# Reordering of the first normalisation/modulation stage, with the two index-query projections accumulated chunk by chunk in PSUM while the modulated activations are produced

A Trainium2 kernel in Tile, reviewed for correctness before it was run.

## The reference

~~~python
import math
import jax, jax.numpy as jnp
from jax import lax
import numpy as np
D_MODEL = 1024
BATCH = 1
SEQ = 1024
DEPTH = 1
N_BRANCH = 4
BRANCH_W = 256
BLOCK_Q = 128
ROPE_THETA = 10000.0
EPS = 1e-6
POS_OFFSET_MAX = 1024
CONV_CH = BRANCH_W
CONV_K = 31
DIFF_VD = 64
DIFF_QK = 32
DIFF_HEADS = BRANCH_W // DIFF_VD
SB_HD = 64
SB_HEADS = BRANCH_W // SB_HD
DSA_HD = 64
DSA_HEADS = BRANCH_W // DSA_HD
IDX_HEADS = 8
IDX_HD = 32
TOPK_MAX = 256
D_FF = 2816
FFN_CONV_K = 3
SPLIT_SIZES = (
    2 * CONV_CH,
    DIFF_HEADS * 2 * DIFF_QK,
    DIFF_HEADS * 2 * DIFF_QK,
    DIFF_HEADS * DIFF_VD,
    SB_HEADS * SB_HD,
    SB_HEADS * SB_HD,
    SB_HEADS * SB_HD,
    DSA_HEADS * DSA_HD,
    DSA_HD,
    DSA_HD,
    IDX_HEADS * IDX_HD,
    IDX_HD,
    IDX_HEADS,
    N_BRANCH * D_MODEL,
)
D_IN = sum(SPLIT_SIZES)
SPLIT_POINTS = tuple(sum(SPLIT_SIZES[: i + 1]) for i in range(len(SPLIT_SIZES) - 1))
kernel_name = "hybrid_gated_four_mixer_block"
def rmsnorm(x, g):
    x32 = x.astype(jnp.float32)
    y = x32 * lax.rsqrt(jnp.mean(x32 * x32, axis=-1, keepdims=True) + EPS)
    return (y * g.astype(jnp.float32)).astype(x.dtype)
def layernorm(x, g, b):
    x32 = x.astype(jnp.float32)
    mu = jnp.mean(x32, axis=-1, keepdims=True)
    xc = x32 - mu
    y = xc * lax.rsqrt(jnp.mean(xc * xc, axis=-1, keepdims=True) + EPS)
    return (y * g.astype(jnp.float32) + b.astype(jnp.float32)).astype(x.dtype)
def rope(x, pos):
    d = x.shape[-1]
    inv_freq = ROPE_THETA ** (-jnp.arange(0, d, 2, dtype=jnp.float32) / d)
    ang = pos.astype(jnp.float32)[..., None] * inv_freq
    ang = ang.reshape(ang.shape[:2] + (1,) * (x.ndim - 3) + ang.shape[-1:])
    cos, sin = jnp.cos(ang), jnp.sin(ang)
    x1, x2 = jnp.split(x.astype(jnp.float32), 2, axis=-1)
    return jnp.concatenate([x1 * cos - x2 * sin, x2 * cos + x1 * sin], axis=-1).astype(x.dtype)
def causal_dwconv(x, w, b):
    k = w.shape[0]
    y = lax.conv_general_dilated(
        x, w[:, None, :].astype(x.dtype), window_strides=(1,), padding=[(k - 1, 0)],
        dimension_numbers=('NWC', 'WIO', 'NWC'), feature_group_count=x.shape[-1])
    return y + b.astype(x.dtype)
def conformer_conv(u, conv_w, conv_b, ln_g, ln_b):
    a, g = jnp.split(u, 2, axis=-1)
    h = a * jax.nn.sigmoid(g)
    h = causal_dwconv(h, conv_w, conv_b)
    h = layernorm(h, ln_g, ln_b)
    return jax.nn.silu(h)
def diff_attention(q, k, v, pos, lam, lam_init, subln_g):
    q = rope(q, pos)
    k = rope(k, pos)
    b, s_len = q.shape[0], q.shape[1]
    scale = DIFF_QK ** -0.5
    outs = []
    for t0 in range(0, s_len, BLOCK_Q):
        t1 = t0 + BLOCK_Q
        s = jnp.einsum('bqhmd,bkhmd->bhmqk', q[:, t0:t1], k[:, :t1]).astype(jnp.float32) * scale
        mask = jnp.arange(t1)[None, :] <= jnp.arange(t0, t1)[:, None]
        p = jax.nn.softmax(jnp.where(mask, s, -jnp.inf), axis=-1)
        a = p[:, :, 0] - lam * p[:, :, 1]
        outs.append(jnp.einsum('bhqk,bkhd->bqhd', a.astype(v.dtype), v[:, :t1]))
    o = jnp.concatenate(outs, axis=1)
    o = rmsnorm(o, subln_g) * (1.0 - lam_init)
    return o.reshape(b, s_len, -1)
def stick_breaking_attention(q, k, v):
    b, s_len = q.shape[0], q.shape[1]
    scale = SB_HD ** -0.5
    outs = []
    for t0 in range(0, s_len, BLOCK_Q):
        t1 = t0 + BLOCK_Q
        z = jnp.einsum('bqhd,bkhd->bhqk', q[:, t0:t1], k[:, :t1]).astype(jnp.float32) * scale
        strict = jnp.arange(t1)[None, :] < jnp.arange(t0, t1)[:, None]
        log_keep = jnp.where(strict, jax.nn.log_sigmoid(-z), 0.0)
        later = lax.cumsum(log_keep, axis=3, reverse=True) - log_keep
        w = jnp.where(strict, jnp.exp(jax.nn.log_sigmoid(z) + later), 0.0)
        outs.append(jnp.einsum('bhqk,bkhd->bqhd', w.astype(v.dtype), v[:, :t1]))
    o = jnp.concatenate(outs, axis=1)
    return o.reshape(b, s_len, -1)
def dsa_attention(q, k, v, qi, ki, wi, pos):
    q = rope(q, pos)
    k = rope(k, pos)
    qi = rope(qi, pos)
    ki = rope(ki, pos)
    b, s_len = q.shape[0], q.shape[1]
    topk = min(TOPK_MAX, s_len // 4)
    wi = wi.astype(jnp.float32) * IDX_HEADS ** -0.5
    scale = DSA_HD ** -0.5
    gather = jax.vmap(lambda arr, idx: arr[idx])
    outs = []
    for t0 in range(0, s_len, BLOCK_Q):
        t1 = t0 + BLOCK_Q
        kl = min(s_len, max(t1, topk))
        qpos = jnp.arange(t0, t1)
        logits = jnp.einsum('bqhd,bkd->bqhk', qi[:, t0:t1], ki[:, :kl]).astype(jnp.float32) * IDX_HD ** -0.5
        score = jnp.einsum('bqhk,bqh->bqk', jax.nn.relu(logits), wi[:, t0:t1])
        score = jnp.where(jnp.arange(kl)[None, None, :] <= qpos[None, :, None], score, -jnp.inf)
        _, idx = lax.top_k(score, topk)
        k_sel = gather(k, idx)
        v_sel = gather(v, idx)
        s = jnp.einsum('bqhd,bqkd->bqhk', q[:, t0:t1], k_sel).astype(jnp.float32) * scale
        valid = (idx <= qpos[None, :, None])[:, :, None, :]
        p = jax.nn.softmax(jnp.where(valid, s, -jnp.inf), axis=-1)
        outs.append(jnp.einsum('bqhk,bqkd->bqhd', p.astype(v.dtype), v_sel))
    o = jnp.concatenate(outs, axis=1)
    return o.reshape(b, s_len, -1)
def hybrid_mixer(h, pos, w_in, conv_w, conv_b, ln_g, ln_b, lam_q1, lam_k1, lam_q2, lam_k2,
                 lam_init, subln_g, w_branch, w_out):
    b, s_len, _ = h.shape
    z = h @ w_in
    (u_a, q_b, k_b, v_b, q_c, k_c, v_c, q_d, k_d, v_d, qi_d, ki_d, wi_d, gates) = jnp.split(
        z, SPLIT_POINTS, axis=-1)
    o_a = conformer_conv(u_a, conv_w, conv_b, ln_g, ln_b)
    f32 = jnp.float32
    lam = (jnp.exp(jnp.sum(lam_q1.astype(f32) * lam_k1.astype(f32)))
           - jnp.exp(jnp.sum(lam_q2.astype(f32) * lam_k2.astype(f32))) + lam_init)
    o_b = diff_attention(q_b.reshape(b, s_len, DIFF_HEADS, 2, DIFF_QK),
                         k_b.reshape(b, s_len, DIFF_HEADS, 2, DIFF_QK),
                         v_b.reshape(b, s_len, DIFF_HEADS, DIFF_VD), pos, lam, lam_init, subln_g)
    o_c = stick_breaking_attention(q_c.reshape(b, s_len, SB_HEADS, SB_HD),
                                   k_c.reshape(b, s_len, SB_HEADS, SB_HD),
                                   v_c.reshape(b, s_len, SB_HEADS, SB_HD))
    o_d = dsa_attention(q_d.reshape(b, s_len, DSA_HEADS, DSA_HD), k_d, v_d,
                        qi_d.reshape(b, s_len, IDX_HEADS, IDX_HD), ki_d, wi_d, pos)
    g = jax.nn.sigmoid(gates.astype(f32)).astype(h.dtype).reshape(b, s_len, N_BRANCH, D_MODEL)
    merged = g[:, :, 0] * (o_a @ w_branch[0])
    for i, o in ((1, o_b), (2, o_c), (3, o_d)):
        merged = merged + g[:, :, i] * (o @ w_branch[i])
    return merged @ w_out
def conv_ffn(h, w_up, conv_w, conv_b, w_down):
    u = causal_dwconv(h @ w_up, conv_w, conv_b)
    gate, val = jnp.split(u, 2, axis=-1)
    return (jax.nn.silu(gate) * val) @ w_down
def setup_inputs(seed: int = 0) -> dict:
    key = jax.random.key(seed)
    ks = jax.random.split(key, 26)
    f32 = jnp.float32
    def nrm(k, shape, scale):
        return jax.random.normal(k, shape, f32) * scale
    x = nrm(ks[0], (BATCH, SEQ, D_MODEL), 1.0)
    c = nrm(ks[1], (BATCH, D_MODEL), 1.0)
    positions = (jnp.arange(SEQ, dtype=jnp.int32)[None, :]
                 + jax.random.randint(ks[2], (BATCH, 1), 0, POS_OFFSET_MAX, dtype=jnp.int32))
    return {
        'x': x,
        'c': c,
        'positions': positions,
        'ada_w': nrm(ks[3], (DEPTH, D_MODEL, 6 * D_MODEL), 0.5 * D_MODEL ** -0.5),
        'ada_b': nrm(ks[4], (DEPTH, 6 * D_MODEL), 0.01),
        'mix_pre_g': 1.0 + nrm(ks[5], (DEPTH, D_MODEL), 0.05),
        'mix_post_g': 1.0 + nrm(ks[6], (DEPTH, D_MODEL), 0.05),
        'ffn_pre_g': 1.0 + nrm(ks[7], (DEPTH, D_MODEL), 0.05),
        'ffn_post_g': 1.0 + nrm(ks[8], (DEPTH, D_MODEL), 0.05),
        'w_in': nrm(ks[9], (DEPTH, D_MODEL, D_IN), D_MODEL ** -0.5),
        'conv_a_w': nrm(ks[10], (DEPTH, CONV_K, CONV_CH), CONV_K ** -0.5),
        'conv_a_b': nrm(ks[11], (DEPTH, CONV_CH), 0.01),
        'conv_a_ln_g': 1.0 + nrm(ks[12], (DEPTH, CONV_CH), 0.05),
        'conv_a_ln_b': nrm(ks[13], (DEPTH, CONV_CH), 0.01),
        'lam_q1': nrm(ks[14], (DEPTH, DIFF_QK), 0.1),
        'lam_k1': nrm(ks[15], (DEPTH, DIFF_QK), 0.1),
        'lam_q2': nrm(ks[16], (DEPTH, DIFF_QK), 0.1),
        'lam_k2': nrm(ks[17], (DEPTH, DIFF_QK), 0.1),
        'diff_subln_g': 1.0 + nrm(ks[18], (DEPTH, DIFF_VD), 0.05),
        'w_branch': nrm(ks[19], (DEPTH, N_BRANCH, BRANCH_W, D_MODEL), BRANCH_W ** -0.5),
        'w_out': nrm(ks[20], (DEPTH, D_MODEL, D_MODEL), D_MODEL ** -0.5),
        'w_up': nrm(ks[21], (DEPTH, D_MODEL, 2 * D_FF), D_MODEL ** -0.5),
        'ffn_conv_w': nrm(ks[22], (DEPTH, FFN_CONV_K, 2 * D_FF), FFN_CONV_K ** -0.5),
        'ffn_conv_b': nrm(ks[23], (DEPTH, 2 * D_FF), 0.01),
        'w_down': nrm(ks[24], (DEPTH, D_FF, D_MODEL), D_FF ** -0.5),
    }
def reference(x, c, positions, ada_w, ada_b, mix_pre_g, mix_post_g, ffn_pre_g, ffn_post_g,
              w_in, conv_a_w, conv_a_b, conv_a_ln_g, conv_a_ln_b, lam_q1, lam_k1, lam_q2, lam_k2,
              diff_subln_g, w_branch, w_out, w_up, ffn_conv_w, ffn_conv_b, w_down):
    c_act = jax.nn.silu(c)
    for l in range(DEPTH):
        lam_init = 0.8 - 0.6 * math.exp(-0.3 * l)
        mod = c_act @ ada_w[l] + ada_b[l]
        sh1, sc1, g1, sh2, sc2, g2 = [m[:, None, :] for m in jnp.split(mod, 6, axis=-1)]
        h = rmsnorm(x, mix_pre_g[l]) * (1.0 + sc1) + sh1
        y = hybrid_mixer(h, positions, w_in[l], conv_a_w[l], conv_a_b[l], conv_a_ln_g[l],
                         conv_a_ln_b[l], lam_q1[l], lam_k1[l], lam_q2[l], lam_k2[l], lam_init,
                         diff_subln_g[l], w_branch[l], w_out[l])
        x = x + g1 * rmsnorm(y, mix_post_g[l])
        h = rmsnorm(x, ffn_pre_g[l]) * (1.0 + sc2) + sh2
        y = conv_ffn(h, w_up[l], ffn_conv_w[l], ffn_conv_b[l], w_down[l])
        x = x + g2 * rmsnorm(y, ffn_post_g[l])
    return x
_drawn_inputs = setup_inputs
def setup_inputs(seed=0):
    import zlib
    import numpy as np
    out = dict(_drawn_inputs(seed))
    spreads = {}
    factors = {'ada_b': 3.397,
     'mix_pre_g': 3.171,
     'mix_post_g': 3.632,
     'ffn_pre_g': 2.908,
     'ffn_post_g': 4.264,
     'conv_a_b': 22.041,
     'conv_a_ln_g': 6.95,
     'conv_a_ln_b': 64.0,
     'lam_q1': 8.0,
     'lam_k1': 8.0,
     'lam_q2': 200.0,
     'lam_k2': 8.0,
     'diff_subln_g': 6.537,
     'ffn_conv_b': 8.0}
    for name, (base, spread) in spreads.items():
        noise = np.random.default_rng([zlib.crc32(name.encode()), seed]).standard_normal(out[name].shape)
        drawn = base * np.exp(spread * noise) if base else spread * noise
        out[name] = __import__('jax').numpy.asarray(drawn.astype(out[name].dtype))
    for name, factor in factors.items():
        out[name] = (out[name] * factor).astype(out[name].dtype)
    return out
~~~

## The kernel before

This version passed the check below.

Parts that the change does not touch are left out, as marked.

~~~python
import math
from contextlib import ExitStack
import numpy as np
import concourse.bass as bass
import concourse.tile as tile
from concourse import mybir
from concourse._compat import with_exitstack
F32 = mybir.dt.float32
F32R = mybir.dt.float32r
BF = mybir.dt.bfloat16
I32 = mybir.dt.int32
U16 = mybir.dt.uint16
I16 = mybir.dt.int16
AF = mybir.ActivationFunctionType
OP = mybir.AluOpType
AX = mybir.AxisListType
PSUM = bass.MemoryType.PSUM
DRAM = bass.MemoryType.DRAM
S = 1024
D = 1024
P = 128
NK = D // P
NT = S // P
DFF = 2816
NF = DFF // P
EPS = 1e-6
TOPK = 256
NEG = -1.0e30
O_UA, O_QB, O_KB, O_VB = 0, 512, 768, 1024
O_QC, O_KC, O_VC = 1280, 1536, 1792
O_QD, O_KD, O_VD, O_QI, O_KI, O_WI, O_G = 2048, 2304, 2368, 2432, 2688, 2720, 2728
def _halves(base, heads, hd):
    h = hd // 2
    lo = [base + j * hd + i for j in range(heads) for i in range(h)]
# ... lines 35 to 56 left out
W_TILES = _w_in_tiles()
W_INDEX = {(n, i): j for j, (n, i, _) in enumerate(W_TILES)}
NW = len(W_TILES)
ADA_BLOCKS = []
# ... lines 61 to 67 left out
PK = {}
# ... lines 69 to 72 left out
for _n, _w in (("c", 8), ("adab", 48), ("p1", 8), ("p2", 8), ("g1", 8), ("g2", 8), ("caw", 62), ("cab", 2),
               ("lng", 2), ("lnb", 2), ("sub", 1), ("fw", 132), ("fb", 44), ("lam", 128),
               ("inv16", 1), ("inv32", 1), ("sgn", 1), ("nb", 6), ("dn", 6), ("nn", 6)):
    PKN = _pk(_n, _w)
V_T = [7, 6, 3, 2]
A_T = [5, 4]
NV = len(V_T)
def kc(t):
    return V_T.index(t) if t in V_T else NV + A_T.index(t)
TWO_PI = 2.0 * math.pi
# ... lines 83 to 85 left out
MAGIC = 12582912.0
@with_exitstack
def tile_hybrid_block(ctx, tc, x, pos, ada, pk, cst, w_in, w_br, w_out, w_up, w_dn, out):
    nc = tc.nc
    def pool(name, bufs, space=None, side=None):
        kw = {} if space is None else {"space": space}
        return tc.tile_pool(name=name, bufs=bufs, side=side, reuse_waits="tile", **kw)
    V, G, A, PE = nc.vector, nc.gpsimd, nc.scalar, nc.tensor
# ... lines 94 to 97 left out
    pkt = fix.tile([P, PKN], F32, name="pkt")
    dma(pkt, pk)
    def pc(name, a=0, b=None):
        o, n = PK[name]
        return pkt[:, o + a:o + (n if b is None else b)]
    ctile = fix.tile([P, 4 * P], F32, name="ctile")
    ident = ctile[:, 0:P]
    blk64 = ctile[:, 3 * P:4 * P]
    identb = fix.tile([P, P], BF, name="identb")
    maskb = fix.tile([P, P], BF, name="maskb")
    maskc = fix.tile([P, P], BF, name="maskc")
    ones = fix.tile([P, P], F32, name="ones")
    V.memset(ones, 1.0)
    zcol = fix.tile([P, 5], F32, name="zcol")
# ... lines 112 to 117 left out
    A1 = fix.tile([P, NK], F32, name="A1")
    B1 = fix.tile([P, NK], F32, name="B1")
    A2 = fix.tile([P, NK], F32, name="A2")
    B2 = fix.tile([P, NK], F32, name="B2")
    neglam = fix.tile([P, 1], F32, name="neglam")
    Gm = fix.tile([P, NK], F32, name="Gm")
    Gf = fix.tile([P, NK], F32, name="Gf")
    qk_s = dram.tile([14, 2 * P, S], F32, name="qk_s")
    v_s = dram.tile([5, P, S], F32, name="v_s")
    ua_s = dram.tile([4, P, S], F32, name="ua_s")
    sg_s = dram.tile([32, P, S], F32, name="sg_s")
    o_s = dram.tile([8, P, S], F32, name="o_s")
    x1_s = dram.tile([NT, P, D], F32, name="x1_s")
    hf_s = dram.tile([P, NK, 512], F32, name="hf_s")
    act_s = dram.tile([NF, P, S], F32, name="act_s")
    grow_s = dram.tile([P, D], F32, name="grow_s")
    QK = {}
# ... lines 135 to 143 left out
    def split_w(src, wpool=None, E=None):
        wpool = wpool or wp
        raw = wr.tile([P, D], F32, name="wraw", tag="w")
        dma(raw, src)
        hi = wpool.tile([P, D], F32R, name="whi", tag="w")
        lo = wpool.tile([P, D], F32R, name="wlo", tag="w")
        A.copy(hi, raw)
        (E or G).tensor_tensor(out=lo, in0=raw, in1=hi.bitcast(F32), op=OP.subtract)
        return hi, lo
    cst_c = fix.tile([P, 8, 32], F32, name="cst_c")
    V.memset(cst_c, 0.0)
    cact = fix.tile([P, 8], F32, name="cact")
    def ada_chunk(m, pool_ps, tag, wr):
        ps = pool_ps.tile([P, 512], F32, name="adaps", tag=tag)
        for g0 in (0, 2):
            pts = []
            for g in (g0, g0 + 1):
                pt = wr.tile([P, D], F32, name="adaw", tag="w")
                dma(pt, ada[m, g])
                pts.append(pt)
            for r in range(2):
                for g in (g0, g0 + 1):
                    PE.matmul(ps[32 * g:32 * g + 32], cst_c[:, 2 * g + r, :],
                              pts[g - g0][:, r * 512:r * 512 + 512],
                              start=(r == 0), stop=(r == 1), tile_position=(0, 32 * g))
        return ps
    def mod_cols(m, ps_pool, tag, epool, etag, wpool):
        ps = ada_chunk(m, ps_pool, tag, wpool)
        e = epool.tile([P, 512], F32, name="adae", tag=etag)
        A.copy(e, ps)
        cp = ps_pool.tile([P, 512], F32, name="adac", tag=tag)
        for b in range(4):
            PE.matmul(cp[:, b:b + 1], e[:, b * P:(b + 1) * P], ones[:, 0:1], start=True, stop=True)
        md = mdp.tile([P, 4], F32, name="md", tag="md")
        if m < 4:
            V.tensor_tensor(out=md, in0=cp[:, 0:4], in1=pc("adab", 4 * m, 4 * m + 4), op=OP.add)
        else:
            A.copy(md, cp[:, 0:4])
            G.tensor_tensor(out=md, in0=md, in1=pc("adab", 4 * m, 4 * m + 4), op=OP.add)
        return md
    def mod_affine(m, Adst, Bdst, gname, *pools):
        md = mod_cols(m, *pools)
        c = slice(2 * (m % 4), 2 * (m % 4) + 2)
        E = V if m < 4 else G
        E.tensor_scalar(out=Adst[:, c], in0=md[:, 0:4:2], scalar1=onec, scalar2=zcol[:, 3:4], op0=OP.add, op1=OP.add)
        E.tensor_tensor(out=Adst[:, c], in0=Adst[:, c], in1=pc(gname, c.start, c.stop), op=OP.mult)
        E.tensor_copy(Bdst[:, c], md[:, 1:4:2])
    def mod_gate(m, dst, gname, *pools):
        md = mod_cols(m, *pools)
        c = slice(4 * (m % 2), 4 * (m % 2) + 4)
        (V if m < 4 else G).tensor_tensor(out=dst[:, c], in0=md, in1=pc(gname, c.start, c.stop), op=OP.mult)
    def spread_row(dst, col, ps_pool, tag, dpool, dtag):
        for j0 in (0, 4):
            ps = ps_pool.tile([P, 512], F32, name="row", tag=tag)
            dg = dpool.tile([P, 4, P], F32, name="diag", tag=dtag)
            for j in range(4):
                V.tensor_scalar(out=dg[:, j, :], in0=ident, scalar1=col[:, j0 + j:j0 + j + 1], scalar2=None,
                                op0=OP.mult)
            PE.matmul(ps, ones, dg.rearrange("p a b -> p (a b)"), start=True, stop=True)
            A.copy(dst[:, j0 * P:j0 * P + 512], ps)
    def rstd_of(ss, sm):
        V.tensor_scalar(out=sm[:, 1:2], in0=ss, scalar1=1.0 / D, scalar2=EPS, op0=OP.mult, op1=OP.add)
# ... lines 206 to 211 left out
    upx = ctx.enter_context(ExitStack())
    pmm = upx.enter_context(pool("pmm", 2, PSUM))
    psx = ExitStack()
    pss = psx.enter_context(pool("pss", 2, PSUM))
    ptt = psx.enter_context(pool("ptt", 2, PSUM))
    NSPILL = 22
    HP = 100000
# ... lines 219 to 221 left out
    with ExitStack() as mix:
# ... lines 223 to 225 left out
        hH = hp.tile([P, NK, S], F32R, name="hH")
        hL = hp.tile([P, NK, S], F32R, name="hL")
        tabctx = ExitStack()
        stp = tabctx.enter_context(pool("stp", 5))
        tabp = tabctx.enter_context(pool("tabp", 1))
        tabs = {}
        with pool("xtp", 1) as xtp, pool("adp", 8) as adp:
            xT = xtp.tile([P, NK, S], F32, name="xT")
            ss = xtp.tile([P, NT], F32, name="ss")
            rs = xtp.tile([P, NT], F32, name="rs")
            xts = []
            for t in range(NT):
                xt = adp.tile([P, D], F32, name="xt", tag="w")
# ... lines 239 to 246 left out
                junk = stp.tile([P, D], F32, name="junk", tag="st")
# ... lines 248 to 253 left out
                for j0 in (0, 4):
                    pt = ptt.tile([P, 4, P], F32, name="xtr", tag="t")
                    for j in range(4):
                        PE.transpose(pt[:, j, :], xt[:, (j0 + j) * P:(j0 + j + 1) * P], ident)
                    dst = xT[:, j0:j0 + 4, t * P:(t + 1) * P]
                    if j0:
                        A.copy(dst, pt)
                    else:
                        V.tensor_copy(dst, pt)
            posi = stp.tile([P, S], I32, name="posi", tag="st")
            dma(posi, dap(pos, 0, [[0, P], [1, S]]))
            for m in range(4):
                mod_affine(m, A1, B1, "g1", pmm, "mm", stp, "st", adp)
                for j in (2 * m, 2 * m + 1):
                    V.tensor_scalar(out=xT[:, j, :], in0=xT[:, j, :], scalar1=A1[:, j:j + 1],
                                    scalar2=B1[:, j:j + 1], op0=OP.mult, op1=OP.add)
                    A.copy(hH[:, j, :], xT[:, j, :])
                    V.tensor_tensor(out=hL[:, j, :], in0=xT[:, j, :], in1=hH[:, j, :].bitcast(F32),
                                    op=OP.subtract)
            posf = stp.tile([P, S], F32, name="posf", tag="st")
            V.tensor_copy(posf, posi)
            for kind in ("inv16", "inv32"):
                ang = stp.tile([P, S], F32, name="ang", tag="st")
                V.tensor_scalar(out=ang, in0=posf, scalar1=pc(kind), scalar2=None, op0=OP.mult)
                kk = stp.tile([P, S], F32, name="kk", tag="st")
                V.tensor_scalar(out=kk, in0=ang, scalar1=float(np.float32(1.0 / TWO_PI)), scalar2=MAGIC,
                                op0=OP.mult, op1=OP.add)
                V.tensor_scalar(out=kk, in0=kk, scalar1=MAGIC, scalar2=None, op0=OP.subtract)
                for c in (_C1, _C2, _C3):
                    V.scalar_tensor_tensor(out=ang, in0=kk, scalar=-float(c), in1=ang,
# ... lines 284 to 286 left out
                sn = tabp.tile([P, S], F32, name="sin" + kind)
                cs = tabp.tile([P, S], F32, name="cos" + kind)
                A.activation(sn, ang, AF.Sin, scale=pc("sgn"))
                A.activation(cs, ang, AF.Abs)
                A.activation(cs, cs, AF.Sin, bias=halfpi, scale=-1.0)
                tabs[kind] = (cs, sn)
        lamt = fix.tile([P, 32], F32, name="lamt")
        lams = fix.tile([P, 2], F32, name="lams")
# ... lines 295 to 299 left out
        lam_init = 0.8 - 0.6 * math.exp(-0.3 * 0)
        V.tensor_tensor(out=neglam, in0=lams[:, 1:2], in1=lams[:, 0:1], op=OP.subtract)
        V.tensor_scalar(out=neglam, in0=neglam, scalar1=lam_init, scalar2=None, op0=OP.subtract)
        def proj(name, i, consume):
            hi, lo = split_w(w_in[W_INDEX[(name, i)]])
            for hf in range(2):
                ps = pmm.tile([P, 512], F32, name="mm", tag="mm")
                n = 0
                cs = slice(hf * 512, hf * 512 + 512)
                for k in range(NK):
                    ks = slice(k * P, (k + 1) * P)
                    for a, b in ((hi, hH), (hi, hL), (lo, hH)):
                        PE.matmul(ps, a[:, ks], b[:, k, cs], start=(n == 0), stop=(n == 3 * NK - 1))
                        n += 1
                consume(hf, cs, ps)
        def store_hl(name, i, hi, lo, nh, rows_, halves):
            base = qkslot(name, i) * 2 * P * S
            for pcx, tl in ((0, hi), (1, lo)):
                tb = tl.bitcast(F32)
                for j in range(nh):
                    row = base + (2 * j + pcx) * rows_ * S
                    if halves:
                        h = rows_ // 2
                        for f in range(2):
                            dma(dap(qk_s, row + f * h * S, [[S, h], [1, S]]), tb[(f * nh + j) * h:(f * nh + j + 1) * h])
                    else:
                        dma(dap(qk_s, row, [[S, rows_], [1, S]]), tb[j * rows_:(j + 1) * rows_])
# ... lines 327 to 329 left out
        def rope_tile(name, i, kind, nh, hd, scale=None, E=G):
            cs_t, sn_t = tabs[kind]
            r = stp.tile([P, S], F32, name="r", tag="st")
            sw = stp.tile([P, S], F32, name="sw", tag="st")
            hi = stp.tile([P, S], F32R, name="rhi", tag="st")
            lo = sw.bitcast(F32R)
            def consume(hf, cs, ps):
                sc = 1.0 if scale is None else scale
                A.activation(sw[0:64, cs], ps[64:128], AF.Copy, scale=sc)
                A.activation(sw[64:128, cs], ps[0:64], AF.Copy, scale=sc)
                if E is V:
                    V.tensor_tensor(out=r[:, cs], in0=ps, in1=cs_t[:, cs], op=OP.mult)
                else:
                    A.activation(r[:, cs], ps, AF.Copy, scale=sc)
                    E.tensor_tensor(out=r[:, cs], in0=r[:, cs], in1=cs_t[:, cs], op=OP.mult)
                E.tensor_tensor(out=sw[:, cs], in0=sw[:, cs], in1=sn_t[:, cs], op=OP.mult)
                E.tensor_tensor(out=r[:, cs], in0=r[:, cs], in1=sw[:, cs], op=OP.add)
                A.copy(hi[:, cs], r[:, cs])
                E.tensor_tensor(out=lo[:, cs], in0=r[:, cs], in1=hi[:, cs].bitcast(F32), op=OP.subtract)
            proj(name, i, consume)
            store_hl(name, i, hi, lo, nh, hd, True)
        wiT = hp.tile([P, NT, 8], F32, name="wiT")
        vd = hp.tile([P, NT, 64], F32, name="vd")
        def small_tile(name, kind, extra, E):
            cs_t, sn_t = tabs[kind]
            r = stp.tile([P, S], F32, name="r", tag="st")
            sw = stp.tile([P, S], F32, name="sw", tag="st")
            hi = stp.tile([P, S], F32R, name="rhi", tag="st")
            lo = sw.bitcast(F32R)
            def consume(hf, cs, ps):
                A.copy(sw[0:32, cs], ps[32:64])
                A.copy(sw[32:64, cs], ps[0:32])
                A.copy(sw[64:128, cs], ps[64:128])
                if E is V:
                    V.tensor_tensor(out=r[0:64, cs], in0=ps[0:64], in1=cs_t[0:64, cs], op=OP.mult)
                else:
                    A.copy(r[0:64, cs], ps[0:64])
                    E.tensor_tensor(out=r[0:64, cs], in0=r[0:64, cs], in1=cs_t[0:64, cs], op=OP.mult)
                if extra is not None:
                    A.copy(r[64:96, cs], ps[0:32])
                E.tensor_tensor(out=sw[0:64, cs], in0=sw[0:64, cs], in1=sn_t[0:64, cs], op=OP.mult)
                E.tensor_tensor(out=r[0:32, cs], in0=r[0:32, cs], in1=sw[0:32, cs], op=OP.add)
                E.tensor_tensor(out=r[32:64, cs], in0=r[32:64, cs], in1=sw[32:64, cs], op=OP.subtract)
                A.copy(hi[0:64, cs], r[0:64, cs])
                E.tensor_tensor(out=lo[0:64, cs], in0=r[0:64, cs], in1=hi[0:64, cs].bitcast(F32),
                                op=OP.subtract)
            proj(name, 0, consume)
            return r, sw, hi, lo
        for i in range(2):
            rope_tile("qi", i, "inv16", 4, 32, E=V)
        r, sw, hi, lo = small_tile("ki", "inv16", 1, V)
        base = qkslot("ki", 0) * 2 * P * S
        for pcx, tl in ((0, hi), (1, lo)):
            for f in range(2):
                dma(dap(qk_s, base + (pcx * 32 + f * 16) * S, [[S, 16], [1, S]]),
                    tl.bitcast(F32)[32 * f:32 * f + 16])
        pw = ptt.tile([P, NT, 32], F32, name="pw", tag="t")
        for t in range(NT):
            PE.transpose(pw[:, t, :], r[64:96, t * P:(t + 1) * P], ident[64:96, 64:96])
        V.tensor_scalar(out=wiT, in0=pw[:, :, 16:24], scalar1=8.0 ** -0.5, scalar2=None, op0=OP.mult)
        NB = NT - 2
        off = [0]
        for t in range(2, NT):
            off.append(off[-1] + (t + 1) * P)
        NTOT = off[-1]
        def scores(ps, n, stacks, msk):
            for c0 in range(0, n, 512):
                c1 = min(n, c0 + 512)
                last = msk is not None and c1 == n
                for si, (a, b) in enumerate(stacks):
                    PE.matmul(ps[:, c0:c1], a, b[:, c0:c1], start=(si == 0),
                              stop=(si == len(stacks) - 1 and not last))
                if last:
                    PE.matmul(ps[:, n - P:n], identb, msk, start=False, stop=True)
        def transposes(src, t, dst, engs):
            for g0 in range(0, t + 1, 4):
                g1 = min(t + 1, g0 + 4)
                ps = ptt.tile([P, 4, P], F32, name="tr", tag="t")
                for g in range(g0, g1):
                    PE.transpose(ps[:, g - g0, :], src[:, g * P:(g + 1) * P], ident)
                e = engs[(g0 // 4) % len(engs)]
                if e is A:
                    A.copy(dst[:, g0:g1, :], ps[:, 0:g1 - g0, :])
                else:
                    e.tensor_copy(dst[:, g0:g1, :], ps[:, 0:g1 - g0, :])
        def attend(av, t, vals, aTs):
            for kt in range(t + 1):
                for hh in range(2):
                    PE.matmul(av[64 * hh:64 * hh + 64, :], vals[hh](kt), aTs[hh][:, kt, :],
                              start=(kt == 0), stop=(kt == t), tile_position=(0, 64 * hh))
        with pool("scp", 1) as scp, ExitStack() as scx:
            score = scp.tile([P, NTOT], F32, name="score")
            sct = lambda t: score[:, off[t - 2]:off[t - 1]]
            with pool("iqk", 4) as iqk, pool("itm", 3) as itm:
                hi_pri.enter_context(tc.high_priority(HP))
                kis = iqk.tile([P, S], F32R, name="kis", tag="qk")
# ... lines 426 to 428 left out
                for h in range(8):
                    qs = iqk.tile([P, S], F32R, name="qis", tag="qk")
                    b0 = (qkslot("qi", h // 4) * 2 * P + (h % 4) * 64) * S
                    load_rows(qs.bitcast(F32), b0, 64, 2)
                    for t in range(2, NT):
                        n = (t + 1) * P
                        ps = pss.tile([P, S], F32, name="sc", tag="s")
                        scores(ps, n, [(qs[:, t * P:(t + 1) * P], kis)], None)
                        tmp = itm.tile([P, S], F32, name="rl", tag="rl")
                        A.activation(tmp[:, :n], ps[:, :n], AF.Relu, scale=32.0 ** -0.5)
                        if h == 0:
                            V.tensor_scalar(out=sct(t), in0=tmp[:, :n], scalar1=wiT[:, t, h:h + 1],
# ... lines 441 to 448 left out
            def plain_tile(name, i, dst, func=AF.Copy, pool=None):
                o = (pool or stp).tile([P, S], F32, name="pl", tag="st")
                def consume(hf, cs, ps):
                    A.activation(o[:, cs], ps, func)
                proj(name, i, consume)
                dma(dst, o)
            def hl_tile(name, i, scale):
                hi = stp.tile([P, S], F32R, name="chi", tag="st")
                zf = stp.tile([P, S], F32, name="czf", tag="st")
                lo = zf.bitcast(F32R)
                def consume(hf, cs, ps):
                    A.activation(hi[:, cs], ps, AF.Copy, scale=scale)
                    A.activation(zf[:, cs], ps, AF.Copy, scale=scale)
                    G.tensor_tensor(out=lo[:, cs], in0=zf[:, cs], in1=hi[:, cs].bitcast(F32), op=OP.subtract)
                proj(name, i, consume)
                store_hl(name, i, hi, lo, 2, 64, False)
            gq = [(br, c) for br in range(4) for c in range(NK)]
            def gate_tile():
                br, c = gq.pop(0)
                def consume(hf, cs, ps):
                    o = gtp.tile([P, 512], F32, name="gt", tag="g")
                    A.copy(o, ps)
                    dma(sg_s[br * NK + c][:, cs], o)
                proj("g", br * NK + c, consume)
            adx = ExitStack()
            adq = adx.enter_context(pool("adq", 4, side="right"))
            if True:
                aq = (ptt, "t", adq, "w", adq)
                plain = [("vc", i, v_s[i], AF.Copy) for i in range(2)] + \
                    [("vb", i, v_s[2 + i], AF.Copy) for i in range(2)] + \
                    [("ua", i, ua_s[i], AF.Sigmoid if i >= 2 else AF.Copy) for i in range(4)]
                for m, (name, i, dst, func) in enumerate(plain, 4):
                    plain_tile(name, i, dst, func)
                    if m < 8:
                        mod_affine(m, A2, B2, "g2", *aq)
                    elif m < 10:
                        mod_gate(m, Gm, "p1", *aq)
                    else:
                        mod_gate(m, Gf, "p2", *aq)
            r, sw, hi, lo = small_tile("kdvd", "inv32", None, G)
            base = qkslot("kdvd", 0) * 2 * P * S
            for pcx, tl in ((0, hi), (1, lo)):
                dma(dap(qk_s, base + pcx * 64 * S, [[S, 64], [1, S]]), tl.bitcast(F32)[0:64])
            pw = ptt.tile([P, NT, 64], F32, name="pw", tag="t")
            for t in range(NT):
                PE.transpose(pw[:, t, :], sw[64:128, t * P:(t + 1) * P], ident[64:128, 64:128])
            V.tensor_copy(vd, pw)
            for i in range(2):
                rope_tile("qd", i, "inv32", 2, 64, scale=0.125)
            for i in range(2):
                hl_tile("qc", i, 0.125)
                hl_tile("kc", i, 1.0)
            for i in range(2):
                rope_tile("qb", i, "inv16", 4, 32)
                rope_tile("kb", i, "inv16", 4, 32)
            dqk = scx.enter_context(pool("dqk", 5))
            with pool("rad", 1) as rad, pool("radj", 1) as radj, pool("rada", 1) as rada:
                key = rad.tile([P, NTOT], BF, name="key")
                keyt = lambda t: key[:, off[t - 2]:off[t - 1]]
                cnt = rad.tile([P, NB], F32, name="cnt")
                ge = rad.tile([P, NB], F32, name="ge")
                sg_ = rad.tile([P, NB], F32, name="sg_")
                kreq = rad.tile([P, NB], F32, name="kreq")
                Ti = rad.tile([P, 2, NB], I32, name="Ti")
                T1 = rad.tile([P, NB], F32, name="T1")
                T2 = rad.tile([P, NB], F32, name="T2")
                cf = rad.tile([P, NB], F32, name="cf")
                Tx = rad.tile([P, NB], F32, name="Tx")
                Bn = rad.tile([P, NB], F32, name="Bn")
                kq = rad.tile([P, NB], F32, name="kq")
                sgs = rad.tile([P, NB], F32, name="sgs")
                sgn = rad.tile([P, NB], F32, name="sgn")
                def count(dst, src, t, scal, op):
                    j = radj.tile([P, S], BF, name="junkb", tag="j")
# ... lines 523 to 526 left out
                def search_v(T, dt, bits):
                    v = slice(0, NV)
                    V.memset(T[:, v], 0.0)
                    for b in range(bits - 1, -1, -1):
# ... lines 531 to 536 left out
                def search_a(T, dt, bits):
                    a = slice(NV, NB)
                    V.memset(Bn[:, a], 0.5 - float(1 << (bits - 1)))
                    V.tensor_tensor(out=kq[:, a], in0=pc("nn", NV), in1=kreq[:, a], op=OP.subtract)
                    V.tensor_tensor(out=kq[:, a], in0=kq[:, a], in1=kreq[:, a], op=OP.subtract)
                    for b in range(bits - 1, -1, -1):
                        for t in A_T:
                            k = slice(kc(t), kc(t) + 1)
                            n = (t + 1) * P
                            j = rada.tile([P, S], BF, name="junka", tag="j")
                            A.activation(j[:, :n], keyt(t).bitcast(dt), AF.Sign, bias=Bn[:, k], accum_out=sgs[:, k])
                            A.activation(sgn[:, k], sgs[:, k], AF.Sign, bias=kq[:, k])
                            A.activation(Bn[:, k], sgn[:, k], AF.Identity, bias=Bn[:, k],
                                         scale=-0.5 * float(1 << b))
                    A.activation(T[:, a], Bn[:, a], AF.Copy, scale=-1.0)
                for t in range(2, NT):
                    count(cnt, sct(t), t, 0.0, OP.is_ge)
# ... lines 554 to 563 left out
                for t in A_T + V_T:
                    count(cnt, keyt(t).bitcast(I16), t, T1[:, kc(t):kc(t) + 1], OP.is_gt)
                    e = radj.tile([P, S], BF, name="eqb", tag="j")
# ... lines 567 to 570 left out
                    V.tensor_tensor(out=keyt(t).bitcast(U16), in0=score.bitcast(U16)[:, 2 * c:2 * off[t - 1]:2],
                                    in1=e[:, :n], op=OP.mult)
                V.tensor_tensor(out=kreq, in0=kreq, in1=cnt, op=OP.subtract)
                search_a(T2, U16, 16)
                search_v(T2, U16, 16)
# ... lines 576 to 592 left out
            with pool("dp", 4) as dp, \
                    pool("da", 3) as da, pool("dot", 1) as dot, pool("ds", 8) as dsm:
                tc.keep_in_program_order(A.preload_act_table_set("natural_log_exp_and_others"))
                kds = dqk.tile([P, S], F32R, name="kds", tag="qk")
                b0 = qkslot("kdvd", 0) * 2 * P * S
                dma(kds.bitcast(F32), dap(qk_s, b0, [[S, P], [1, S]]))
                for pr in range(2):
                    qs = []
                    for hh in range(2):
                        for pcx in range(2):
                            q = dqk.tile([P, S], F32R, name="qds", tag="qk")
# ... lines 604 to 606 left out
                    oT = dot.tile([P, S], F32, name="oT", tag="o")
                    for t in range(NT - 1, -1, -1):
# ... lines 609 to 611 left out
                        for hh in range(2):
                            ps = pss.tile([P, S], F32, name="sc", tag="s")
                            st2 = [(qs[2 * hh][:, tb], kds), (qs[2 * hh + 1][:, tb], kds)]
                            p_ = dp.tile([P, S], F32, name="pd", tag="p")
                            sm = dsm.tile([P, 4], F32, name="sm", tag="sm")
# ... lines 617 to 631 left out
                            aT = da.tile([P, NT, P], F32, name="aT", tag="aT")
                            transposes(p_, t, aT, (A,))
                            aTs.append(aT)
                        av = ptt.tile([P, P], F32, name="av", tag="t")
# ... lines 636 to 643 left out
        hpads = [cc.tile([P, 30 + S], F32, name=f"hpad{i}") for i in range(2)]
        def load_v(pool, base):
            v = pool.tile([P, NT, 256], F32, name="vtok", tag="v")
            for i in range(2):
                vt = stp.tile([P, S], F32, name="vt", tag="st")
                dma(vt, v_s[base + i])
                for g0 in (0, 4):
                    ps = ptt.tile([P, 4, P], F32, name="tr", tag="t")
# ... lines 652 to 655 left out
        with pool("cqk", 6) as cqk, pool("cv", 1) as cv, \
                pool("cp", 6) as cp, pool("ca", 4) as ca:
            vv = load_v(cv, 0)
            for pr in range(2):
                ks, qs = [], []
                for hh in range(2):
                    k = cqk.tile([P, S], F32R, name="kcs", tag="qk")
# ... lines 663 to 665 left out
                    for pcx in range(2):
                        q = cqk.tile([P, S], F32R, name="qcs", tag="qk")
# ... lines 668 to 670 left out
                oT = stp.tile([P, S], F32, name="oT", tag="st")
                for t in range(NT):
# ... lines 673 to 675 left out
                    for hh in range(2):
                        ps = pss.tile([P, S], F32, name="sc", tag="s")
                        scores(ps, n, [(qs[2 * hh][:, tb], ks[hh]), (qs[2 * hh + 1][:, tb], ks[hh])], maskc)
                        l_ = cp.tile([P, S], F32, name="l_", tag="p")
                        r_ = cp.tile([P, S], F32, name="r_", tag="p")
# ... lines 681 to 690 left out
                        aT = ca.tile([P, NT, P], F32, name="aT", tag="aT")
                        transposes(r_, t, aT, (V, A))
                        aTs.append(aT)
                    av = ptt.tile([P, P], F32, name="av", tag="t")
# ... lines 695 to 698 left out
        with pool("bqk", 8) as bqk, pool("bv", 1) as bv, \
# ... lines 700 to 702 left out
            for pr in range(2):
                st = {}
                for hh in range(2):
                    for m in range(2):
                        mp = 4 * pr + 2 * hh + m
                        for nm in ("qb", "kb"):
                            tl = bqk.tile([P, S], F32R, name=nm + "s", tag="qk")
# ... lines 710 to 716 left out
                oT = stp.tile([P, S], F32, name="oT", tag="st")
                for t in range(NT):
# ... lines 719 to 721 left out
                    for hh in range(2):
                        sm = bsm.tile([P, 8], F32, name="smb", tag="sm")
                        pp = []
                        for m in range(2):
                            ps = pss.tile([P, S], F32, name="sc", tag="s")
                            scores(ps, n, [(st[hh, m, "qb"][:, tb], st[hh, m, "kb"])], maskb)
                            p_ = bp.tile([P, S], F32, name="pb", tag="p")
# ... lines 729 to 740 left out
                        aT = ba.tile([P, NT, P], F32, name="aT", tag="aT")
                        transposes(pp[0], t, aT, (A, V))
                        aTs.append(aT)
                    av = ptt.tile([P, P], F32, name="av", tag="t")
# ... lines 745 to 747 left out
                sq = bp.tile([P, S], F32, name="sq", tag="p")
                A.activation(sq, oT, AF.Square)
                for hf in range(2):
                    cs = slice(hf * 512, hf * 512 + 512)
                    ms = ptt.tile([P, 512], F32, name="ms", tag="t")
# ... lines 753 to 762 left out
        rst = cc.tile([P, S], F32, name="rst")
        for i in range(2):
            hpad = hpads[i]
            hc = cc.tile([P, S], F32, name=f"hc{i}")
# ... lines 767 to 778 left out
        for hf in range(2):
            cs = slice(hf * 512, hf * 512 + 512)
            mu = ptt.tile([P, 512], F32, name="mu", tag="t")
# ... lines 782 to 787 left out
            va = ptt.tile([P, 512], F32, name="va", tag="t")
# ... lines 789 to 800 left out
        accs = [accp.tile([P, S], F32, name=f"macc{c}") for c in range(NK)]
        with pool("sgp", 3, side="right") as sgp:
            for bi, br in enumerate((3, 2, 1, 0)):
# ... lines 804 to 811 left out
                for c in range(NK):
                    sg = sgp.tile([P, S], F32, name="sgl", tag="w")
# ... lines 814 to 819 left out
                    ps = pss.tile([P, S], F32, name="brp", tag="s")
# ... lines 821 to 834 left out
    def split_blk(wpool, r, E):
        b = wpool.tile([P, 2, 512], F32R, name="wblk", tag="w")
# ... lines 837 to 839 left out
    def load_up(j, rp):
        r1 = rp.tile([P, D], F32, name="wr1", tag="w")
        r2 = rp.tile([P, D], F32, name="wr2", tag="w")
# ... lines 843 to 845 left out
    def product(j, a, b):
# ... lines 847 to 849 left out
        ps = pmm.tile([P, 512], F32, name="ups", tag="mm") if bk < 2 else \
            px.tile([P, 512], F32, name="ups", tag=f"u{bk}")
# ... lines 852 to 861 left out
    with pool("mg", 2) as mgp, pool("sms", 8) as sms, wox:
        wo = {}
        def load_wo(hf, kp, wpool, E):
            wo[hf, kp] = tuple(v.rearrange("p (a b) -> p a b", a=2) for v in split_w(w_out[hf, kp], wpool, E))
        mH = [(mgp if hf else big).tile([P, NK, 512], F32R, name="mhi", tag="b") for hf in range(2)]
        mL = [(mgp if hf else big).tile([P, NK, 512], F32R, name="mlo", tag="b") for hf in range(2)]
# ... lines 868 to 876 left out
        with pool("tmp", 7, side="right") as tmp, pool("grp", 1, side="right") as grp:
            for kp in range(4):
                load_wo(1, kp, obp, V if kp % 2 else G)
            grow0 = grp.tile([P, D], F32, name="grow0")
            spread_row(grow0, Gm, ptt, "t", tmp, "t")
            grow1 = tmp.tile([P, D], F32, name="grow1s", tag="t")
            spread_row(grow1, Gf, ptt, "t", tmp, "t")
            dma(grow_s, grow1)
            for t in range(NT):
# ... lines 886 to 890 left out
                xt = tmp.tile([P, D], F32, name="xt2", tag="t")
                dma(xt, x[tb, :])
                ps = pss.tile([P, D], F32, name="yps", tag="s")
# ... lines 894 to 906 left out
                sm = sms.tile([P, 8], F32, name="sm2", tag="sm")
                jk = tmp.tile([P, D], F32, name="jk", tag="t")
# ... lines 909 to 913 left out
                sm2 = sms.tile([P, 8], F32, name="sm3", tag="sm")
# ... lines 915 to 917 left out
                if t == 0:
                    h2H = big.tile([P, NK, 512], F32R, name="h2h", tag="b")
                    h2L = big.tile([P, NK, 512], F32R, name="h2l", tag="b")
                if t == NT // 2:
                    f1 = big.tile([P, NK, 512], F32, name="hf1", tag="b")
                    f0 = big.tile([P, NK, 512], F32, name="hf0", tag="b")
                    dma(f0, hf_s)
                hf32 = f1[:, :, tl] if half else jk.rearrange("p (a b) -> p a b", b=P)
                for j0 in (0, 4):
                    pt = ptt.tile([P, 4, P], F32, name="h2t", tag="t")
# ... lines 928 to 937 left out
                else:
                    k0, k1 = slice(0, 4), slice(4, 8)
                    a0, a1 = f0, f1
                    E = V if t == NT - 1 else G
# ... lines 942 to 945 left out
    with pool("tb", 4) as tb_, pool("wsp", 1) as wsp, pool("wb", 6) as wb, pool("wr2", 2) as wr2, pool("pt", 5) as ptp:
        p1s, p2s = {}, {}
        def prep(j, r1, r2, w, E):
            sf = wsp.tile([P, 3, 512], F32, name="wsum", tag="s")
# ... lines 950 to 960 left out
        def first(j, ps=None):
            ps = ps or product(j, "a11", "b11")
            p1s[j] = ptp.tile([P, 512], F32, name="p1", tag="p")
# ... lines 964 to 973 left out
        th = {b: tb_.tile([P, 8, 512], F32R, name="th", tag="t") for b in ("t2", "t1", "t4", "b22")}
# ... lines 975 to 980 left out
        for k in range(4):
            t2 = ptp.tile([P, 512], F32, name="t2", tag="p")
# ... lines 983 to 991 left out
        th["t3"] = big.tile([P, 8, 512], F32R, name="th3", tag="b")
        for k in range(4):
            split_t("t3", k, f1[:, k])
        ub = big.tile([P, 4, S], F32, name="ub", tag="b")
# ... lines 996 to 1016 left out
        def early(i, j):
            b = wb.tile([P, 2, 512], F32R, name="wblk", tag="w")
# ... lines 1019 to 1023 left out
        for j in range(NF):
# ... lines 1025 to 1028 left out
            else:
                ae = wsp.tile([P, 3, 512], F32, name="acte", tag="s")
                eops = [early(i, f) for i, f in enumerate((0, 1))]
            p1 = p1s.pop(j)
            u2, u4, u3 = (ptp.tile([P, 512], F32, name=nm, tag="p") for nm in ("u2", "u4", "u3"))
# ... lines 1034 to 1048 left out
        CH = [[0, 1]] + [list(range(j, j + 4)) for j in range(2, 14, 4)] + [list(range(14, 18)), list(range(18, NF))]
        upx.close()
        pd = ctx.enter_context(pool("pd", 4, PSUM))
        yps = [pd.tile([P, D], F32, name="dps", tag="d") for t in range(4)]
# ... lines 1053 to 1063 left out
    with pool("wdn", 20) as wdn, pool("adn", 20) as adn, pool("adr", 4) as adr, pool("dt", 5) as dtp, pool("grq", 1) as grq, \
            pool("sme", 8) as sme:
        def acts(j, half, rp, hp_, tag):
            raw = rp.tile([P, 512], F32, name="actw", tag=tag)
            dma(raw, act_s[j][:, half * 512:half * 512 + 512])
            hi = hp_.tile([P, 512], F32R, name="acth", tag=tag)
            lo = hp_.tile([P, 512], F32R, name="actl", tag=tag)
# ... lines 1071 to 1073 left out
        grow1 = grq.tile([P, D], F32, name="grow1")
        dma(grow1, grow_s)
        for half in range(2):
            for ci, ch in enumerate(CH):
# ... lines 1078 to 1080 left out
                if ci == 0:
                    yps = [pd.tile([P, D], F32, name="dps", tag="d") for t in range(4)]
                for t in range(4):
# ... lines 1084 to 1090 left out
                    sm = sme.tile([P, 8], F32, name="sm4", tag="sm")
                    jk = dtp.tile([P, D], F32, name="jk2", tag="u")
                    yg = dtp.tile([P, D], F32, name="yg", tag="u")
                    x1 = dtp.tile([P, D], F32, name="x1l", tag="u")
# ... lines 1095 to 1156 left out
def build(nc, arrays):
    import concourse.tile as _tile
    args = {n: nc.dram_tensor("in_" + n, a.shape, mybir.dt.from_np(a.dtype), kind="ExternalInput").ap()
            for n, a in arrays.items()}
    o = nc.dram_tensor("out_y", (S, D), F32, kind="ExternalOutput").ap()
# ... lines 1162 to 1173 left out
~~~

## The change

The rotary sine and cosine tables are built first, and the modulation of the mixer input moves after them. As each 128-row chunk of the modulated input becomes available in its high and low parts, the matmuls of both "qi" projections for that chunk are issued at once, accumulating into two full-width PSUM tiles. TensorE then works while the modulation weights are still arriving, and `rope_tile` gets a `done` argument so it can consume the finished PSUM tile instead of calling `proj`.

~~~diff
--- before.py
+++ after.py
@@ -261,16 +261,8 @@
                     else:
                         V.tensor_copy(dst, pt)
             posi = stp.tile([P, S], I32, name="posi", tag="st")
             dma(posi, dap(pos, 0, [[0, P], [1, S]]))
-            for m in range(4):
-                mod_affine(m, A1, B1, "g1", pmm, "mm", stp, "st", adp)
-                for j in (2 * m, 2 * m + 1):
-                    V.tensor_scalar(out=xT[:, j, :], in0=xT[:, j, :], scalar1=A1[:, j:j + 1],
-                                    scalar2=B1[:, j:j + 1], op0=OP.mult, op1=OP.add)
-                    A.copy(hH[:, j, :], xT[:, j, :])
-                    V.tensor_tensor(out=hL[:, j, :], in0=xT[:, j, :], in1=hH[:, j, :].bitcast(F32),
-                                    op=OP.subtract)
             posf = stp.tile([P, S], F32, name="posf", tag="st")
             V.tensor_copy(posf, posi)
             for kind in ("inv16", "inv32"):
                 ang = stp.tile([P, S], F32, name="ang", tag="st")
@@ -289,8 +281,26 @@
                 A.activation(sn, ang, AF.Sin, scale=pc("sgn"))
                 A.activation(cs, ang, AF.Abs)
                 A.activation(cs, cs, AF.Sin, bias=halfpi, scale=-1.0)
                 tabs[kind] = (cs, sn)
+            qi_ps = []
+            for i in range(2):
+                qi_ps.append((pss.tile([P, S], F32, name="qips", tag="s"), split_w(w_in[W_INDEX[("qi", i)]])))
+            for m in range(4):
+                mod_affine(m, A1, B1, "g1", pmm, "mm", stp, "st", adp)
+                for j in (2 * m, 2 * m + 1):
+                    V.tensor_scalar(out=xT[:, j, :], in0=xT[:, j, :], scalar1=A1[:, j:j + 1],
+                                    scalar2=B1[:, j:j + 1], op0=OP.mult, op1=OP.add)
+                    A.copy(hH[:, j, :], xT[:, j, :])
+                    V.tensor_tensor(out=hL[:, j, :], in0=xT[:, j, :], in1=hH[:, j, :].bitcast(F32),
+                                    op=OP.subtract)
+                    ks = slice(j * P, (j + 1) * P)
+                    for ps, (hi, lo) in qi_ps:
+                        for n, (a, b) in enumerate(((hi, hH), (lo, hH), (hi, hL))):
+                            for hf in range(2):
+                                cs = slice(hf * 512, hf * 512 + 512)
+                                PE.matmul(ps[:, cs], a[:, ks], b[:, j, cs], start=(j == 0 and n == 0),
+                                          stop=(j == NK - 1 and n == 2))
         lamt = fix.tile([P, 32], F32, name="lamt")
         lams = fix.tile([P, 2], F32, name="lams")
         for i in range(2):
             V.tensor_tensor(out=lamt, in0=pc("lam", 64 * i, 64 * i + 32), in1=pc("lam", 64 * i + 32, 64 * i + 64),
@@ -326,9 +336,9 @@
                         dma(dap(qk_s, row, [[S, rows_], [1, S]]), tb[j * rows_:(j + 1) * rows_])
         def load_rows(dst, off, rows_, reps):
             for j in range(reps):
                 dma(dst[j * rows_:(j + 1) * rows_], dap(qk_s, off, [[S, rows_], [1, S]]))
-        def rope_tile(name, i, kind, nh, hd, scale=None, E=G):
+        def rope_tile(name, i, kind, nh, hd, scale=None, E=G, done=None):
             cs_t, sn_t = tabs[kind]
             r = stp.tile([P, S], F32, name="r", tag="st")
             sw = stp.tile([P, S], F32, name="sw", tag="st")
             hi = stp.tile([P, S], F32R, name="rhi", tag="st")
@@ -345,9 +355,14 @@
                 E.tensor_tensor(out=sw[:, cs], in0=sw[:, cs], in1=sn_t[:, cs], op=OP.mult)
                 E.tensor_tensor(out=r[:, cs], in0=r[:, cs], in1=sw[:, cs], op=OP.add)
                 A.copy(hi[:, cs], r[:, cs])
                 E.tensor_tensor(out=lo[:, cs], in0=r[:, cs], in1=hi[:, cs].bitcast(F32), op=OP.subtract)
-            proj(name, i, consume)
+            if done is None:
+                proj(name, i, consume)
+            else:
+                for hf in range(2):
+                    cs = slice(hf * 512, hf * 512 + 512)
+                    consume(hf, cs, done[:, cs])
             store_hl(name, i, hi, lo, nh, hd, True)
         wiT = hp.tile([P, NT, 8], F32, name="wiT")
         vd = hp.tile([P, NT, 64], F32, name="vd")
         def small_tile(name, kind, extra, E):
@@ -375,9 +390,9 @@
                                 op=OP.subtract)
             proj(name, 0, consume)
             return r, sw, hi, lo
         for i in range(2):
-            rope_tile("qi", i, "inv16", 4, 32, E=V)
+            rope_tile("qi", i, "inv16", 4, 32, E=V, done=qi_ps[i][0])
         r, sw, hi, lo = small_tile("ki", "inv16", 1, V)
         base = qkslot("ki", 0) * 2 * P * S
         for pcx, tl in ((0, hi), (1, lo)):
             for f in range(2):
~~~

## The check

The check is the build for the chip, then a run in the instruction-level simulator with its race detector on. The run must end, and the outputs must be finite and agree with the reference within bounds. The ways it can end:

A. it passes
B. a data race: two accesses to the same memory (SBUF, PSUM or DRAM) that nothing orders, a PSUM bank conflict among them
C. a semaphore race: a wait that different increments can meet, or an increment or clear that is not ordered with a wait and can change what the wait sees
D. deadlock or hang: instructions wait on each other for ever, whether the build finds the cycle, the simulator stops, or the run times out
E. NaN or inf turns up in an output or on the way
F. wrong values: finite, but they differ from the reference by more than the check allows
G. a read of memory that was never written or still holds another tile's data, or an access out of bounds
H. the build refuses the kernel: no space, an operand or instruction that the hardware rules do not allow, or a check of the builder such as low-precision accumulation
I. the chip stops the program with an error

## The review, before the run

**Accumulation groups.** Each `qips` tile is [128, 1024] fp32, which is two banks, and each `ps[:, cs]` half is exactly one bank. `start=(j == 0 and n == 0)` is true once per half, because the `hf` loop is innermost and both halves see it. `stop=(j == NK - 1 and n == 2)` is also true once per half. Each bank receives 8 × 3 = 24 matmuls, the same 3·NK as `proj`. The four open groups sit in four different banks, so no start clears another group's written-bits (the Trainium skill, "PSUM — Partial Sum Buffer": a start clears bits over its whole bank for the quadrants written). The `ada_chunk` and `adac` matmuls issued between them go to `pmm`, which has other banks. Safe.

**PSUM slots.** `pmm` holds 2 banks, `ptt` 2 and `pss` 2 × 2, which makes 8 with nothing added. Both `pss` slots are held from the first chunk until the two `rope_tile` calls read them. Of the PSUM pools, the visible code between uses only `pmm`, and the omitted lam lines continue a small vector reduction. `small_tile("ki")` uses `pmm` and then `ptt`. The next tag "s" tile is `sc` in the scoring loop, after both consumers in program order. No cycle.

**Weight slots.** `qi_ps` keeps two `(hi, lo)` pairs alive through the whole modulation loop, so four `wp` tiles are live together. The first matmuls at j = 0 need all four and none can be released before j = 7. The `wp` pool's declaration is not shown. With fewer than four buffers the build would deadlock. `proj` takes two tiles per call, so ordinary double buffering already means four. No other `wp` tile is requested until the "ki" projection, after the last qi matmul. The `raw` tiles are released after the copy and the subtract. `wp` must already be open before `xtp`, since the code between that block and `proj` opens no pool. This is the place that deserves the least trust.

**`stp`, five slots.** `posi`, `posf`, `ang` and `kk` make four. For the second kind, `posf` plus the old and new `ang`/`kk` make at most five, and the old `ang` is released by the activations, the old `kk` before them. The four `adae` tiles now come after, when `posi` and `posf` no longer need to stay. `rope_tile` then takes three slots at a time, as before. Moving the table work earlier reduces pressure.

**`adp`.** Eight `xt` tiles precede sixteen `adaw` tiles in the same order as before. Safe.

**Data dependencies.** Each matmul reads `hH[:, j, :]` or `hL[:, j, :]` after the `A.copy` and `V.tensor_tensor` that write that chunk, and Tile derives the ordering. `a[:, ks]` and `b[:, j, cs]` match `proj`'s indexing. The three products hi·hH, lo·hH and hi·hL are the same set.

**The consumer.** `consume(hf, cs, done[:, cs])` passes a [128, 512] view. `ps[64:128]` and `in0=ps` work on it as on the earlier tile. ScalarE and VectorE both read the bank as before, and Tile serialises accesses within a bank. All 1024 columns and 128 rows are written before they are read.

**Names.** The new loop rebinds `cs`, `ps`, `hi`, `lo`, `n`, `a` and `b` in the outer function. `tabs[kind] = (cs, sn)` has already stored its tiles, and `proj`, `rope_tile` and `split_w` use their own locals. `j` is not rebound inside the inner loops. Safe.

**Numerics.** Only the order of the fp32 sums changes, for qi. The top-k selection could flip a near tie, but the perturbation is of rounding size. The old order was not the reference's order either.

**Space.** No SBUF pool is added or enlarged, and `done` defaults to None for the other callers.

Chances: A 87%, B 2%, C 1%, D 5%, E 0.5%, F 2%, G 1%, H 1%, I 0.5%.

Forecast: A

## The result

The version passed the check. It also gave the right result on a Trainium2 chip.

## Which parts matter

Each of these was run through the same check:

- the change without its part at lines 265 to 272 (from `for m in range(4):`) of the kernel before: gave wrong values ("output 0 (1, 1024, 1024): relative error 8.357e-01 (under 2e-2 is asked for); farthest at (0, 220, 605): 4.905004978179932 for -12.02725601196289")

## Why

**The modulation runs exactly once.** `V.tensor_scalar(out=xT[:, j, :], in0=xT[:, j, :], scalar1=A1[:, j:j + 1],` updates `xT` in place. The change deletes this loop from its old place and puts it after the tables. Over `m in range(4)` and `j in (2 * m, 2 * m + 1)`, each of the 8 chunks is visited once. `mod_affine` has already filled columns 2m and 2m+1 of `A1` and `B1`.

The run with the deletion left out decides this point. That version has both loops, so each chunk becomes A·(A·x + B) + B before its final split into `hH` and `hL`. The run ended with finite output and a relative error of 8.357e-01. Nothing between the two places needs `hH` or `hL`: the code there only prepares positions, tables, two PSUM tiles and the weight splits.

**The accumulation groups stay apart.** A `qips` tile is 1024 fp32 per partition, which is two 2 KiB banks, and each `hf` slice fills one bank. `start=(j == 0 and n == 0)` holds once per bank, followed by 23 adding matmuls. By the Trainium skill's "PSUM — Partial Sum Buffer", a start clears written-bits over its whole bank in the quadrants written. Four open groups are safe because they sit in four banks, while the modulation matmuls between them use `pmm`. On a chip, with `start=(n == 0)` alone, every chunk would overwrite the sum so far (not run).

**The chunks are read after they are written.** The matmul reads `b[:, j, cs]` of `hH` and `hL`. The preceding `A.copy(hH[:, j, :], xT[:, j, :])` and the subtraction write those same chunks, and Tile derives the waits. The three products are those of `proj` in another order.

**The PSUM slots come back.** `qips` takes both slots of tag "s" in `pss`. The next printed request for that tag is `sc` in the scoring loop, which follows both `rope_tile` calls with `done=qi_ps[i][0]`. Tiles of one tag are first written in code order, so the raised priority of scoring cannot put `sc` in front. A further tag "s" tile between the matmuls and those calls would have waited for slots whose readers come later in code order (not run).

**The table work fits in `stp`.** Of five slots, `posf` and two generations of `ang` and `kk` need at most five. The `adae` tiles now come later, when those are free to go.

**Not settled.** The size of `wp`, which holds both weight pairs, is on a line left out. The pass shows that it suffices, not its size. Whether the order of the sums flipped any near tie in the top-k is not shown either; the result stayed within bounds.

## On a chip

This version also gave the right result on a Trainium2 chip, so little stays open for these inputs. For other inputs, rounding from the summation order inside the array could decide a near tie in the index scores differently than the simulator does. This last point rests on the code's top-k search over the projected scores; nothing shown measures it.

## The review in hindsight

The forecast of A was right. The deciding steps were the count of one start and 24 matmuls per bank, four banks for four groups, and the trace of both `pss` slots to the two `rope_tile` calls ahead of any `sc` tile.

One step claims too much: "With fewer than four buffers the build would deadlock." The matmuls of the first `qi` tile need only their own weight pair and `hH`/`hL`, and Tile may reorder other ready work. They could finish and release that pair while the second pair waits. So the code printed does not prove a deadlock with a smaller `wp`, and "ordinary double buffering already means four" is a guess about an unprinted line. Neither changed the outcome.

The review also never noted that the moved loop updates `xT` in place. The left-out run shows that the numbers depend on deleting the old copy.

## What to carry to other kernels

When a loop that updates a buffer in place is moved, confirm that the old copy is gone and count how often each slice is updated: here, keeping both copies gave finite but wrong values. When matmul groups that each begin with a start are left open side by side, give each its own bank, or its own quadrants of a bank, and check that the start flag is true once per group over all loops, since a start clears written-bits over its whole bank in the quadrants written. Then follow each held PSUM slot to its last reader, and check that no tile of the same tag beyond the pool's slots comes before it.
